# Transformer block with sigmoid-scan and differential attention heads and gated feed-forward

A Trainium2 kernel in Tile, and a series of changes to it. Each change is traced through the code, then its result is given.

The kernel projects the normalised input into heads, runs four groups of sigmoid-scan attention (`unit_sb`) and four of differential attention (`unit_diff`), then the output projection and a feed-forward stage over 22 weight pairs. Operands are split into high and low fp16 halves, and `mm3` adds three partial products into PSUM. The attention loop walks `plan` one unit at a time: `Ticks` queues later stages (`values`, `copy`, `power`, `store_high`, `store`) a fixed number of steps ahead, and each step runs its kinds in the order "ev", "", main, "mid", then the rest. Intermediate tiles come from pools with few slots per tag, so the code order of first writes and last reads has to fit those slot counts. Tile adds the semaphores between engines and DMA queues.

## The inputs

The reference program's inputs, by name, type and shape:

~~~text
x: float32 [1, 2048, 1024]
attn_norm_g: float32 [1, 1024]
w_in: float32 [1, 1024, 3072]
diff_q_norm_g: float32 [1, 64]
diff_k_norm_g: float32 [1, 64]
lambda_q1: float32 [1, 64]
lambda_k1: float32 [1, 64]
lambda_q2: float32 [1, 64]
lambda_k2: float32 [1, 64]
diff_subln_g: float32 [1, 128]
w_o: float32 [1, 1024, 1024]
ffn_norm_g: float32 [1, 1024]
w_gate: float32 [1, 1024, 2816]
w_up: float32 [1, 1024, 2816]
w_down: float32 [1, 2816, 1024]
~~~

## The kernel

This version passes the check below. Parts that the changes do not touch are left out, as marked.

~~~python
from contextlib import ExitStack
import concourse.bass as bass
import concourse.tile as tile
from concourse import mybir
from concourse._compat import with_exitstack
F32 = mybir.dt.float32
F16 = mybir.dt.float16
BF16 = mybir.dt.bfloat16
I32 = mybir.dt.int32
AF = mybir.ActivationFunctionType
ALU = mybir.AluOpType
AX = mybir.AxisListType
PSUM = bass.MemoryType.PSUM
S = 2048
D = 1024
KB = D // 128
NT = S // 128
HT = NT // 2
NC = S // 512
DFF = 2816
FB = DFF // 128
SBP = 4
NG = 8
OUT_SC = 2.0 ** -16
LAMBDA_INIT = 0.2
NORM_EPS = 1e-6
SUBLN_EPS = 1e-5
# ... lines 28 to 31 left out
    def at(self, d, fn, kind=""):
        self.due.setdefault(self.n + d, []).append((kind, fn))
    def run(self, kind):
        todo = self.due.pop(self.n, [])
        rest = [t for t in todo if kind is not None and t[0] != kind]
        if rest:
            self.due[self.n] = rest
        for k, fn in todo:
            if kind is None or k == kind:
                fn()
    def step(self):
        while self.n in self.due:
            self.run(None)
        self.n += 1
# ... lines 46 to 55 left out
):
# ... lines 57 to 68 left out
    const = ctx.enter_context(tc.tile_pool(name="const", bufs=1))
    sm = ctx.enter_context(tc.tile_pool(name="sm", bufs=1))
    clock = Ticks()
    def small(name, n=1, bufs=4, dt=F32):
        return sm.tile([128, n], dt, tag=name, name=name, bufs=bufs)
    def pow2_steps(dst, src):
        return [lambda: nc.vector.tensor_scalar(dst, src, 1e-30, None, ALU.max),
                lambda: nc.vector.tensor_scalar(dst.bitcast(I32), dst.bitcast(I32), 0x7F800000,
                                                None, ALU.bitwise_and)]
    def run_steps(steps):
        for fn in steps:
            fn()
# ... lines 81 to 84 left out
    def norm_scale(gt, isc, sc, exp, mx=None):
        if mx is None:
            mx = small("gmx", bufs=1)
        return [lambda: absmax(mx, gt),
                *pow2_steps(mx, mx),
                lambda: nc.vector.tensor_scalar(isc, mx, 2.0 ** -exp, None, ALU.mult),
                lambda: nc.vector.reciprocal(sc, isc),
                lambda: nc.vector.tensor_scalar(gt, gt, sc, None, ALU.mult)]
    def flat(ap):
        return ap.rearrange("p k c -> p (k c)")
    class Split:
        def __init__(self, raw, hi, lo, isw):
            self.a = raw, hi, lo, isw
        def peak(self):
# ... lines 99 to 103 left out
        def take(self):
            self.sw = small("wsw", bufs=3)
            nc.vector.tensor_scalar(self.sw, self.ps, 1e-30, None, ALU.max)
# ... lines 107 to 117 left out
        def high(self):
            raw, hi, _, _ = self.a
            nc.scalar.activation(hi, raw, AF.Copy, scale=self.sw)
        def low(self):
            raw, hi, lo, _ = self.a
            nc.vector.scalar_tensor_tensor(lo, raw, self.sw, hi, ALU.mult, ALU.subtract)
    pe = [0]
    def mm(ps, lhsT, rhs, start, stop):
        pe[0] += rhs.shape[-1] * (rhs.shape[-2] if len(rhs.shape) > 2 else 1)
        nc.tensor.matmul(ps, lhsT=lhsT, rhs=rhs, start=start, stop=stop)
    def mm3(ps, lh, ll, rh, rl, first, last):
        mm(ps, lh, rh, first, False)
        mm(ps, lh, rl, False, False)
        mm(ps, ll, rh, False, last)
    chain = []
    def big(fn, *a, **k):
        fn(*a, **k)
        if chain:
            chain.pop(0)()
# ... lines 137 to 146 left out
    def transpose_split(hn, hi, lo, i, ps_pool, tag, ident):
        t = (ps_pool(tag, KB * 128).rearrange("p (k n) -> p k n", k=KB) if callable(ps_pool)
             else ps_pool.tile([128, KB, 128], F32, tag=tag, name="tT"))
# ... lines 150 to 154 left out
    ones_b = const.tile([128, 128], BF16, name="ones_b")
    mhalf = const.tile([128, 16], F32, name="mhalf")
    rrow = const.tile([128, NG], F32, name="rrow")
# ... lines 158 to 160 left out
    hT_p = hT_x.enter_context(tc.tile_pool(name="hT", bufs=1, side="right"))
    kctx = ExitStack()
    wsp = ctx.enter_context(tc.tile_pool(name="wsp", bufs=6))
    wrp = ctx.enter_context(tc.tile_pool(name="wrp", bufs=1))
    qp = kctx.enter_context(tc.tile_pool(name="qp", bufs=4))
    iso = const.tile([128, 1], F32, name="iso")
    res, wos = {}, []
    def raw_tile():
        return wrp.tile([128, D], F32, tag="raw", name="raw")
    with ExitStack() as actx:
        ac = actx.enter_context(tc.tile_pool(name="ac", bufs=1))
        OWN = (3,)
        kp = actx.enter_context(tc.tile_pool(name="kp", bufs=8 - len(OWN)))
        vp = actx.enter_context(tc.tile_pool(name="vp", bufs=8 - len(OWN)))
        onp = actx.enter_context(tc.tile_pool(name="onp", bufs=2))
        mxp = actx.enter_context(tc.tile_pool(name="mxp", bufs=2))
        rgp = actx.enter_context(tc.tile_pool(name="rgp", bufs=1))
        psp = actx.enter_context(tc.tile_pool(name="psp", bufs=1, space=PSUM))
        psum = psp.tile([128, 8 * 512], F32, name="psum")
# ... lines 180 to 185 left out
        mode, turn = ["first"], {}
        def place(kind, w):
            if kind == "av1":
                turn[kind] = 128 - turn.get(kind, 0)
                n = turn[kind] + (3840 if turn["pj"] % 2 == 0 else 3328)
                return psum[:, n:n + w]
            ps = places[mode[0]][kind]
            n = turn[kind] = (turn.get(kind, -1) + 1) % len(ps)
            return psum[:, ps[n]:ps[n] + w]
        ident = onp.tile([128, 128], F32, tag="on", name="ident")
        nc.sync.dma_start(out=ident, in_=ident_in)
        h_hi = hT_p.tile([128, KB, S], F16, name="h_hi")
        h_lo = hT_p.tile([128, KB, S], F16, name="h_lo")
        sh = ac.tile([128, 1], F32, name="sh")
        ish = ac.tile([128, 1], F32, name="ish")
        ident_b = ac.tile([128, 128], BF16, name="ident_b")
        mask_b = ac.tile([128, 128], BF16, name="mask_b")
        mask_p = ac.tile([128, 2, 128], BF16, name="mask_p")
        nlam = ac.tile([128, 1], F32, name="nlam")
        lnk = ac.tile([128, 1], F32, name="lnk")
        qkg = ac.tile([128, 2, 64], F32, name="qkg")
        ds_sc = ac.tile([128, 1], F32, name="ds_sc")
        nds_sc = ac.tile([128, 1], F32, name="nds_sc")
        gsc = ac.tile([128, NG, 6], F32, name="gsc")
        class Ring:
            def __init__(self, name, n, shape, dt, pool=rgp):
                self.all = [pool.tile(shape, dt, tag=f"{name}{i}", name=name) for i in range(n)]
                self.free = list(self.all)
                self.last = []
            def take(self):
                keep = [not any(t is l for l in self.last) for t in self.free]
                return self.free.pop(keep.index(True) if True in keep else 0)
            def give(self, t):
                self.free.append(t)
# ... lines 220 to 223 left out
        mop = more_x.enter_context(tc.tile_pool(name="mop", bufs=1))
# ... lines 225 to 229 left out
        def settle():
            if not pools:
# ... lines 232 to 236 left out
                for name, bufs in (("csp", 1), ("stp", 2), ("rtp", 1)):
                    pools[name] = actx.enter_context(tc.tile_pool(name=name, bufs=bufs))
# ... lines 239 to 242 left out
        halves_free = []
        def transposed(wh, w):
            if not halves_free:
                t = wts.take()
                halves_free.extend((t[:, 0], t[:, 1]))
            wt = halves_free.pop(0)
            nc.sync.dma_start_transpose(
                out=wt[:, 0:w].rearrange("p (b q) -> p b q", q=128), in_=wh)
            return wt
# ... lines 252 to 255 left out
        def load_constants():
            nc.gpsimd.dma_start(out=mask_b, in_=mask_in[1])
            nc.sync.dma_start(out=mask_t, in_=mask_in[0])
            for i, l in enumerate((lambda_q1, lambda_k1, lambda_q2, lambda_k2)):
                nc.sync.dma_start(out=lam_t[:, i, :], in_=l.to_broadcast([128, 64]))
            nc.sync.dma_start(out=subg, in_=diff_subln_g.rearrange("o p -> p o"))
            nc.sync.dma_start(out=qkg[:, 0, :], in_=diff_q_norm_g.to_broadcast([128, 64]))
            nc.sync.dma_start(out=qkg[:, 1, :], in_=diff_k_norm_g.to_broadcast([128, 64]))
        def constants():
            nc.vector.tensor_copy(ident_b, ident)
            nc.vector.memset(mask_p[:, :, 64:128], -(2.0 ** 120))
            nc.vector.tensor_copy(mask_p[:, :, 0:64], mask_t.rearrange("p (n r) -> p r n", r=2))
            lam_s = small("lam_s", 2, bufs=1)
            for i in range(2):
                nc.vector.tensor_mul(lam_t[:, 2 * i, :], lam_t[:, 2 * i, :],
                                     lam_t[:, 2 * i + 1, :])
                nc.vector.reduce_sum(lam_s[:, i:i + 1], lam_t[:, 2 * i, :], axis=AX.X)
            clock.at(1, lambda: nc.scalar.activation(lam_s, lam_s, AF.Exp), "hi")
            clock.at(2, lambda: lambdas(lam_s))
            for h in range(4):
# ... lines 276 to 302 left out
        END, DONE = "end", "done"
        def prep(g, t, raw=None):
# ... lines 305 to 314 left out
            w2 = wsp.tile([128, 2, KB, 128], F16, tag="ws", name="ws")
# ... lines 316 to 320 left out
            def low():
                sp.low()
                wsl[g].append(w2)
                if t == 2:
                    group_scales(g)
# ... lines 326 to 343 left out
        def total(sp, then):
            totals.append((sp, then))
# ... lines 346 to 365 left out
        def prepare(g):
            enqueue(*[lambda t=t: prepare_one(g, t) for t in range(3)])
# ... lines 368 to 394 left out
        def wo_split(kk):
            raw = wo_load(kk)
            if kk < 6:
                w = wsp.tile([128, 2, KB, 128], F16, tag="ws", name="ws")
                w = w.rearrange("p u k c -> p u (k c)")
            else:
                w = qp.tile([128, 2, 2, 512], F16, tag="q", name="q")
                w = w.rearrange("p u m n -> p u (m n)")
            sc = wo_sc[:, kk:kk + 1]
            def high():
                nc.scalar.activation(w[:, 0], raw, AF.Copy, scale=sc)
            def low():
                nc.vector.scalar_tensor_tensor(w[:, 1], raw, sc, w[:, 0], ALU.mult, ALU.subtract)
                wos.append(w)
                prepared()
            clock.at(2, high, "hi")
            clock.at(3, low)
        def weights(g):
            while len(wsl.get(g, ())) < 3:
                if totals:
                    yield from bank_totals()
                else:
                    yield END
        def halved(ps, hi, lo):
            nc.scalar.activation(hi, ps, AF.Copy, scale=OUT_SC)
            nc.vector.scalar_tensor_tensor(lo, ps, OUT_SC, hi, ALU.mult, ALU.subtract)
        def by_parity(k):
            return k.rearrange("p (r n) -> p r n", r=2)
        def project_sb(c, g):
            cs = slice(c * 512, (c + 1) * 512)
            q = qp.tile([128, 2, 2, 512], F16, tag="q", name="q")[:, 0]
            k = kp.tile([128, 2, 512], F16, tag="k", name="k")
            v = vp.tile([128, 4, 2, 128], F16, tag="v", name="v")
# ... lines 428 to 461 left out
        def project_diff(c, g):
            q = qp.tile([128, 2, 2, 512], F16, tag="q", name="q")
            k = kp.tile([128, 2, 512], F16, tag="k", name="k")
            v = vp.tile([128, 4, 2, 128], F16, tag="v", name="v")
# ... lines 466 to 474 left out
            st = pools["stp"].tile([128, 2, 4, 2, 64], F32, tag="st", name="st")
# ... lines 476 to 508 left out
            def squares():
                r["cs"] = pools["csp"].tile([128, 2, 4, 32], F32, tag="cs", name="cs")
                for n, tab in enumerate((cos_in, sin_in)):
                    nc.sync.dma_start(out=r["cs"][:, n], in_=tab.rearrange(
                        "(i p) f -> p i f", p=128)[:, c * 4:c * 4 + 4, :])
                r["rt"] = pools["rtp"].tile([128, 1024], F32, tag="rt", name="rt")
                r["tmp"] = r["rt"][:, 0:1024].rearrange("p (t j m d) -> p t j m d", t=2, j=4, m=2)
                nc.gpsimd.tensor_mul(r["tmp"].rearrange("p t j m d -> p (t j m) d"), x3, x3)
# ... lines 517 to 542 left out
            def high():
                n2 = r["rt"].bitcast(F16)
                r["n"] = n2[:, 0:1024], n2[:, 1024:2048]
                r["nk"], r["nq"] = (halves(a) for a in r["n"])
                nc.scalar.copy(r["nq"][:, :, :, 0, :], xq)
                nc.scalar.copy(r["nk"][:, :, :, 0, :], xk)
            def low():
                nk, nq = r["nk"], r["nq"]
                nc.gpsimd.tensor_sub(nq[:, :, :, 1, :], xq, nq[:, :, :, 0, :])
                nc.vector.tensor_sub(nk[:, :, :, 1, :], xk, nk[:, :, :, 0, :])
            def turned(dst, n):
                nc.sync.dma_start_transpose(
                    out=dst.rearrange("p m (j n) -> p (m j) n", j=4), in_=n)
# ... lines 556 to 582 left out
        def store_mix(g, t0, n, st):
            nc.sync.dma_start(out=mix_d[g, :, :, t0:t0 + n], in_=st[:, :, 0:n])
# ... lines 585 to 592 left out
        def unit_sb(g, s, c, a, cx, step):
            cd, o = s // 2, (s % 2) * 256
            diag = c == cd
            W = o + 256 if diag else 512
            u = {}
            P = W // 2
            KW = W // 128
            def scores():
                need(g, cd)
                q, k = qkv[g][cd][0], qkv[g][c][1]
                z = u["z"] = place("z", 1024).rearrange("p (h n) -> p h n", h=2)
                qs = slice(o + a * 128, o + a * 128 + 128)
                zs = [z[:, h, 0:W].rearrange("p (r n) -> p r n", r=2) for h in range(2)]
                for j, (x, y) in enumerate(((0, 0), (0, 1), (1, 0))):
                    pe[0] -= W
                    for h in range(2):
                        hs = slice(h * 64, h * 64 + 64)
                        mm(zs[h], q[hs, x, qs], by_parity(k[hs, y])[:, :, 0:P], j == 0,
                           j == 2 and not diag)
                if diag:
                    n = 128 - 64 * a
                    for h in range(2):
                        mm(zs[h][:, :, P - n:P], ident_b, mask_p[:, :, 0:n], False, True)
            def main():
                z, sc = u["z"], scl[g]
                if not gps:
                    gps.extend((pps.take(), pps.take()))
                if a == 0:
                    gps.reverse()
                if g == SBP - 1 and s == 0:
                    retire()
                gp = gps[0].rearrange("p (a h n) -> p a h n", a=2, h=2)[:, a]
                bt = pps.take()
                be = bt[:, 0:2 * W].rearrange("p (h n) -> p h n", h=2)
                nc.scalar.activation(be, z[:, :, 0:W], AF.Sigmoid, scale=sc[:, 0:1])
                nc.scalar.activation(gp[:, :, 0:P], z[:, :, 0:P], AF.Sigmoid, scale=sc[:, 1:2])
                nc.scalar.activation(z[:, :, P:W], z[:, :, P:W], AF.Sigmoid, scale=sc[:, 1:2])
                for h in range(2):
                    ga = gp[:, h, 0:P][:, ::-1]
                    nc.vector.tensor_tensor_scan(
                        ga, ga, z[:, h, P:W][:, ::-1],
                        2.0 ** 14 if diag else cx[a][:, h, 0:1], ALU.mult, ALU.mult)
                nc.vector.tensor_mul(be[:, :, 0:P], be[:, :, 0:P], z[:, :, P:W])
                clock.run("low")
                if diag:
                    nc.vector.memset(gp[:, :, P:P + 1], 2.0 ** 14)
                else:
                    nc.vector.tensor_reduce(gp[:, :, P], cx[a][:, :, 0:1], axis=AX.X, op=ALU.max)
                cx[a] = gp
                b4 = be.rearrange("p h (r n) -> p h r n", r=2)
                nc.gpsimd.tensor_mul(b4, b4, gp[:, :, 1:P + 1].rearrange(
                    "p h (r n) -> p h r n", r=1).to_broadcast([128, 2, 2, P]))
                n = 2 * W
                b2 = be.rearrange("p h n -> p (h n)")
                def turned(w, y):
                    if a == 0:
                        step[y] = wts.take()
                    nc.sync.dma_start_transpose(out=blocks(y)[:, 0:2 * KW, a, :], in_=w)
                def high():
                    wh = u["wh"] = whs.take()
                    nc.scalar.copy(wh[:, 0:n], b2)
                    turned(wh[:, 0:n], 0)
                def low():
                    wl = whs.take()
                    nc.vector.tensor_sub(wl[:, 0:n], b2, u["wh"][:, 0:n])
                    turned(wl[:, 0:n], 1)
                    whs.give(u["wh"])
                    whs.give(wl)
                    pps.give(bt)
                clock.at(2, high, "hi")
                clock.at(3, low, "low")
                if a == 1:
                    clock.at(6 if g < SBP - 1 else 5, values, "")
            def blocks(y):
                return flat(step[y]).rearrange("p (b a q) -> p b a q", a=2, q=128)
            def values():
                if diag:
                    cx["acc"] = place("av", 256)
                acc, v = cx["acc"], qkv[g][c][2]
                for kb in range(KW):
                    vb = kb % (P // 128) * 2 + kb // (P // 128)
                    for j, (x, y) in enumerate(((0, 0), (0, 1), (1, 0))):
                        pe[0] -= 256
                        for h in range(2):
                            hs = slice(h * 64, h * 64 + 64)
                            mm(acc[hs, :], v[:, vb, x, hs],
                               blocks(y)[:, h * KW + kb].rearrange("p a q -> p (a q)"),
                               diag and kb == 0 and j == 0, c == 0 and kb == KW - 1 and j == 2)
                for y in range(2):
                    wts.give(step[y])
                if c == 0:
                    clock.at(2, store, "")
            def store():
                st = mxp.tile([128, 2, 256], F16, tag="mx", name="mxs")
                nc.scalar.activation(st[:, 0, :], cx["acc"], AF.Copy, scale=2.0 ** -14)
                nc.vector.scalar_tensor_tensor(st[:, 1, :], cx["acc"], 2.0 ** -14, st[:, 0, :],
                                               ALU.mult, ALU.subtract)
                clock.at(1, lambda: store_mix(g, s * 256, 256, st))
            return scores, None, main, W, 3 * W + 3 * W + (384 if diag else 0)
        def units_diff(g):
            for i in range(NT):
                L = (i + 1) * 128
                cx = {"p": {}, "chunks": [(b, min(L, b + 1024)) for b in range(0, L, 1024)]}
                for m in (1, 0):
                    for j in range(len(cx["chunks"])):
                        yield unit_diff(g, i, m, j, cx)
        def unit_diff(g, i, m, j, cx):
            L = (i + 1) * 128
            chunks = cx["chunks"]
            b, e = chunks[j]
            n = len(chunks)
            u = {}
            def scores():
                need(g, i // 4)
                q = qkv[g][i // 4][0]
                iq = slice((i % 4) * 128, (i % 4 + 1) * 128)
                z = u["z"] = place("z", 1024)
                for o in range(b, e, 512):
                    W = min(512, e - o)
                    k = qkv[g][o // 512][1]
                    last = o + W == L
                    zz = z[:, o - b:o - b + W]
                    for y in range(2):
                        mm(zz, q[:, y, m, iq], k[:, m, 0:W], y == 0, y == 1 and not last)
                    if last:
                        mm(z[:, L - 128 - b:L - b], ident_b, mask_b, False, True)
            def front():
                if m == 1 and j == 0:
                    cx["mx"] = small("mx", 6, bufs=3)
# ... lines 722 to 730 left out
            def main():
                mx, nb, su = cx["mx"], cx["nb"], cx["su"]
                jj = 2 * j + m
                if j == 0:
                    top = mx[:, m:m + 1] if n == 1 else mx[:, 4 + m:5 + m]
                    nc.scalar.activation(nb[:, m:m + 1], top, AF.Identity, scale=nds_sc, bias=lnk)
                while gps:
                    pps.give(gps.pop())
                cx["t", m, j] = pps.take()
                pt = cx["t", m, j][:, 0:e - b]
                nc.scalar.activation(pt, u["z"][:, 0:e - b], AF.Exp, scale=ds_sc,
                                     bias=nb[:, m:m + 1], accum_out=su[:, jj:jj + 1])
                cx["p"][m, j] = pt
                if m == 0 and j == n - 1:
                    clock.at(1, coefs, "ev")
                    for jc in range(n - 1, -1, -1):
                        clock.at(2 + n - jc, lambda jc=jc: mix(jc))
                        clock.at(3 + n - jc, lambda jc=jc: high(jc), "hi")
                        clock.at(4 + n - jc, lambda jc=jc: low(jc))
                    clock.at(7 + n, values, "mid")
                    clock.at(8 + n, copy, "")
                    clock.at(9 + n, power)
                    clock.at(10 + n, store_high, "hi")
                    clock.at(11 + n, store, "")
            def coefs():
                su, cf = cx["su"], cx["cf"]
                steps = []
                su0, su1 = su[:, 0:1], su[:, 1:2]
                if n == 2:
                    steps.append(lambda: nc.vector.tensor_reduce(
                        su[:, 4:6], su[:, 0:4].rearrange("p (j m) -> p m j", m=2), axis=AX.X,
                        op=ALU.add))
                    su0, su1 = su[:, 4:5], su[:, 5:6]
                steps += [lambda: nc.vector.reciprocal(cf[:, 0:1], su1),
                          lambda: nc.vector.tensor_scalar(cf[:, 1:2], cf[:, 0:1], su0, nlam,
                                                          ALU.mult, ALU.mult)]
                def eps():
                    nc.gpsimd.tensor_scalar(cf[:, 2:3], su0, su0, scl[g][:, 2:3],
                                            ALU.mult, ALU.mult)
                clock.at(1, eps, "hi")
                chain.extend(steps)
            def mix(jc):
                flush()
                p0, p1 = cx["p"][0, jc], cx["p"][1, jc]
                big(nc.vector.scalar_tensor_tensor, p0, p1, cx["cf"][:, 1:2], p0, ALU.mult, ALU.add)
                pps.give(cx["t", 1, jc])
            def high(jc):
                p0 = cx["p"][0, jc]
                w = p0.shape[-1]
                cx["th", jc] = whs.take()
                wh = cx["wh", jc] = cx["th", jc][:, 0:w]
                nc.scalar.copy(wh, p0)
                cx["wt", jc] = [transposed(wh, w)]
            def low(jc):
                p0, wh = cx["p"][0, jc], cx["wh", jc]
                w = p0.shape[-1]
                tl = whs.take()
                wl = tl[:, 0:w]
                big(nc.vector.tensor_sub, wl, p0, wh)
                cx["wt", jc].append(transposed(wl, w))
                for ring, t in ((whs, cx["th", jc]), (whs, tl), (pps, cx["t", 0, jc])):
                    ring.give(t)
            def values():
                acc = cx["acc"] = place("av1", 128)
                for jc in range(n - 1, -1, -1):
                    b0, e0 = chunks[jc]
                    w, wt = e0 - b0, cx["wt", jc]
# ... lines 798 to 806 left out
            def copy():
                on = cx["on"] = onp.tile([128, 128], F32, tag="on", name="on")
                nc.scalar.copy(on, cx["acc"])
                ss = cx["ss"] = small("oss", bufs=4)
                nc.scalar.activation(cx["acc"], cx["acc"], AF.Square, accum_out=ss)
            def power():
                ss = cx["ss"]
                nc.gpsimd.tensor_scalar(ss, ss, 2.0 ** -22 / 128, cx["cf"][:, 2:3], ALU.mult,
                                        ALU.add)
                rsqrt(ss, ss)
            def store_high():
                on, ss = cx["on"], cx["ss"]
                st = mxp.tile([128, 2, 256], F16, tag="mx", name="mxs")
                cx["oh"] = st.rearrange("p a (u d) -> p a u d", u=2)
                nc.scalar.activation(cx["oh"][:, 0, 0, :], on, AF.Copy, scale=ss)
            def store():
                on, ss = cx["on"], cx["ss"]
                oh, st = cx["oh"][:, 0], cx["oh"][:, 1]
                nc.vector.scalar_tensor_tensor(oh[:, 1, :], on, ss, oh[:, 0, :], ALU.mult,
                                               ALU.subtract)
                nc.sync.dma_start_transpose(out=st, in_=oh.rearrange("p u d -> p (u d)"))
                clock.at(1, lambda: store_mix(g, i * 128, 128, st))
            return scores, front, main, (e - b) + (0.35 * L if m == 0 and j == n - 1 else 0), (
                2 * (e - b) + (3 * L if m == 0 and j == n - 1 else 0))
        def own(g):
            return (2, 3) if g < SBP else OWN
        def other(g):
            return () if g + 1 == NG else tuple(range(4 - len(own(g + 1))))
        def filler(g):
            if g == 0:
# ... lines 837 to 850 left out
        def output_sb():
            rp = res["x"] = ExitStack()
            acc_p = rp.enter_context(tc.tile_pool(name="acc", bufs=1, side="right"))
            accs = res["acc"] = [acc_p.tile([128, HT, D], F32, tag=n, name=n)
# ... lines 855 to 857 left out
            def load(i):
                if i % 2 == 0:
                    mt = mts[i // 2] = pools["stp"].tile([128, SBP, 2, 256], F16, tag="st", name="mt")
# ... lines 861 to 893 left out
        def need(g, c):
            while c not in qkv[g]:
                next(fills[g], None)
                tick()
# ... lines 898 to 911 left out
        for t in range(3):
            load_x(t + 1)
            q = qp.tile([128, 2, 2, 512], F16, tag="q", name="raw0")
# ... lines 915 to 963 left out
        PROJ = 3 * KB * 512 * 3
        for g in range(NG):
            us = list((units_sb if g < SBP else units_diff)(g))
            tot = sum(u[3] for u in us[:-4])
            fill = PROJ * len(own(g) + other(g)) + (D * 3 * SBP * NT if g == NG - 1 else 0)
            work = sum(u[4] for u in us) + fill
            first = 10 if g < SBP else 16
            done = 0.0
            for n, (scores, front, main, w, _) in enumerate(us):
                done += w
                plan.append((g, scores, front, main, work * min(1, done / tot),
                             PROJ * min(1, max(0, n - 2) / 11 if g == NG - 1 else (n + 1) / first)))
            fills[g] = filler(g)
        base, fbase, g0 = pe[0], 0, 0
        filled = [0]
        def fill_next(g):
            p0 = pe[0]
            r = next(fills[g], DONE)
            filled[0] += pe[0] - p0
            return r
        ahead = [0]
        def look_ahead(n):
            while ahead[0] < len(plan):
                g = plan[ahead[0]][0]
                if ahead[0] > n + (1 if g < SBP else 2):
                    break
                if g > 0 and ahead[0] > 0 and plan[ahead[0] - 1][0] != g:
                    for _ in fills[g - 1]:
                        tick()
                plan[ahead[0]][1]()
                ahead[0] += 1
        mode[0] = "sb"
        look_ahead(-1)
        since = 0
        for n, (g, scores, front, main, goal, due) in enumerate(plan):
            if g != g0:
                base, fbase, g0, since = pe[0], filled[0], g, 0
            since += 1
            if g == SBP and since in (9, 12):
                mode[0] = "leave" if since == 9 else "diff"
            clock.run("ev")
            if front is not None and (n == 0 or plan[n - 1][0] != g):
                front()
            if n + 1 < len(plan) and plan[n + 1][0] == g and plan[n + 1][2] is not None:
                plan[n + 1][2]()
            for kind in ("", "main", "mid", None):
                main() if kind == "main" else clock.run(kind)
            def short():
                return pe[0] - base < goal or filled[0] - fbase < due
            look_ahead(n)
            if g == NG - 1 and since == 18:
                late[0] = True
            left = 1 if g + 1 < NG else 2
            while left and short() and (n + 2 >= len(plan) or plan[n + 2][0] == g):
                more = fill_next(g)
                if more is DONE:
                    break
                left -= more == END
            clock.step()
# ... lines 1023 to 1030 left out
    HC = D // 2
    ORDER = (1, 2, 6, 5, 7, 4, 3)
    t_p = ctx.enter_context(tc.tile_pool(name="tp", bufs=1, side="right"))
    tq = {k: t_p.tile([128, 2, KB // 2, HC], F16, tag=f"t{k}", name=f"t{k}") for k in ORDER}
    fst = t_p.tile([128, FB // 2, 8], F32, tag="fst", name="fst")
    sh2 = t_p.tile([128, 1], F32, tag="sh2", name="sh2")
    ish2 = t_p.tile([128, 1], F32, tag="ish2", name="ish2")
    spare = accs[1].rearrange("p i d -> p (i d)")
    raws = [spare[:, c:c + 2 * D].rearrange("p (k c) -> p k c", k=KB) for c in (0, 4 * D)]
    J = FB // 2
    def tiny(name, n=1, bufs=1, dt=F32):
        return t_p.tile([128, n], dt, tag=name, name=name, bufs=bufs)
    class Pair:
# ... lines 1044 to 1049 left out
        def tile(self, n):
            self.w[n] = wsp.tile([128, 2, KB, 128], F16, tag="ws", name="fs")
            return self.w[n]
        def peak(self, m):
# ... lines 1054 to 1056 left out
            sq = self.tile(m).rearrange("p m k c -> p (m k c)").bitcast(BF16)
# ... lines 1058 to 1069 left out
        def scales(self):
# ... lines 1071 to 1075 left out
            nc.vector.reciprocal(st[:, 0:2], st[:, 6:8])
            nc.vector.tensor_scalar(st[:, 6:8], st[:, 6:8], ish2, None, ALU.mult)
        def bound(self):
            fs = self.fs = tiny("ffs", 12, bufs=3)
            nc.vector.tensor_scalar(fs[:, 0:4], self.st[:, 2:6], ish2, ish2, ALU.mult, ALU.mult)
            nc.gpsimd.tensor_tensor(fs[:, 0:4], fs[:, 0:4], mhalf[:, 0:4], op=ALU.pow)
        def factors(self):
            fs = self.fs
            nc.vector.reciprocal(fs[:, 0:4], fs[:, 0:4])
            b = fs[:, 0:4].rearrange("p (f m) -> p f m", f=2)
            nc.vector.tensor_mul(fs[:, 4:6], b[:, :, 0], b[:, :, 1])
            run_steps(pow2_steps(fs[:, 4:6], fs[:, 4:6]))
            nc.vector.tensor_scalar(fs[:, 4:6], fs[:, 4:6], D * 2.0 ** (16 - 12), None, ALU.mult)
            nc.vector.reciprocal(fs[:, 6:8], fs[:, 4:6])
            nc.vector.tensor_scalar(fs[:, 8:10], fs[:, 6:8], self.st[:, 7:8], None, ALU.mult)
        def sums(self, n):
            a11, a12, a21, a22 = ([raw[:, k:k + 4, c:c + 128] for raw in raws]
                                  for k, c in ((0, 0), (4, 0), (0, 128), (4, 128)))
            s1 = [res["s1"][:, m] for m in range(2)]
            eng = nc.gpsimd if self.p or self.j else nc.vector
            for x, y, z, op in (((s1, a21, a22, eng.tensor_add),
                                 (a21, a11, a21, eng.tensor_sub)) if n == 0 else
                                ((a11, s1, a11, eng.tensor_sub),
                                 (a12, a12, a11, eng.tensor_sub))):
                for m in range(2):
                    op(x[m], y[m], z[m])
        def split(self, n):
            k = ORDER[n]
            w = self.w[n] if n in self.w else self.tile(n)
            for m in range(2):
                raw = raws[m]
                src = (res["s1"][:, m] if k == 5 else
                       raw[:, (4 if k in (2, 3, 4) else 0):(8 if k in (2, 3, 4) else 4),
                           (128 if k in (4, 7) else 0):(256 if k in (4, 7) else 128)])
                sw = self.st[:, m:m + 1]
                nc.scalar.activation(w[:, m, 0:4], src, AF.Copy, scale=sw)
                nc.vector.scalar_tensor_tensor(w[:, m, 4:8], src, sw, w[:, m, 0:4], ALU.mult,
                                               ALU.subtract)
# ... lines 1114 to 1126 left out
    pw_p = ctx.enter_context(tc.tile_pool(name="pw", bufs=7, space=PSUM))
    pm_p = ctx.enter_context(tc.tile_pool(name="pm", bufs=1, space=PSUM))
    def work():
        return pw_p.tile([128, 512], F32, tag="pw", name="pw")
    def pm():
        return pm_p.tile([128, 512], F32, tag="pm", name="pm")
    res["s1"] = t_p.tile([128, 2, KB // 2, 128], F32, tag="s1", name="s1")
    first = Pair(0, 0)
    g2 = raw_tile()
    def normalised(i, x, hn, rs):
        if i < HT and i % HT >= HT // 2:
            nc.vector.scalar_tensor_tensor(hn, x, rs, g2, ALU.mult, ALU.mult)
        else:
            nc.scalar.activation(hn, x, AF.Copy, scale=rs)
            nc.gpsimd.tensor_mul(hn, hn, g2)
    def split_b(hh, k, src, a):
        nc.scalar.copy(hh[:, 0, :], src)
        def low():
            nc.vector.tensor_sub(hh[:, 1, :], src, hh[:, 0, :])
            h2 = hh.rearrange("p u d -> p (u d)")
            if a < HT:
                t = tq[k].rearrange("p u k t -> p (u k) t")
                nc.sync.dma_start_transpose(out=t[:, :, a * 128:a * 128 + 128], in_=h2)
            else:
                nc.sync.dma_start(out=h_d[k - 1, a - HT], in_=h2)
        clock.at(0, low, "lo")
# ... lines 1153 to 1155 left out
    with ExitStack() as octx:
        mt_p = octx.enter_context(tc.tile_pool(name="mt", bufs=4))
        ot_p = octx.enter_context(tc.tile_pool(name="ot", bufs=4))
        tt_p = octx.enter_context(tc.tile_pool(name="tt", bufs=2))
        hhs = [qp.tile([128, 2, 2, 512], F16, tag="q", name="hh") for _ in range(2)]
# ... lines 1161 to 1164 left out
        def load_o(i):
            mt = mts[i // 2] = mt_p.tile([128, NG - SBP, 2, 256], F16, tag="mt", name="mt")
            for u in range(2):
                nc.sync.dma_start(
                    out=mt[:, :, u, :],
                    in_=mix_d[SBP:NG, :, u, i * 128:i * 128 + 256].rearrange("g p t -> p g t"))
        load_o(8)
        load_o(12)
        nc.sync.dma_start(out=g2, in_=ffn_norm_g.to_broadcast([128, D]))
        load_o(0)
        load_o(4)
        run_steps(norm_scale(g2, ish2, sh2, 7))
        def after(i, pss):
            row = accs[i // HT][:, i % HT, :]
            for n in range(2):
                ns = slice(n * 512, (n + 1) * 512)
                nc.vector.scalar_tensor_tensor(row[:, ns], pss[n], iso, row[:, ns],
                                               ALU.mult, ALU.add)
            if i >= HT:
                nc.sync.dma_start(out=x_d[i - HT], in_=row)
                return
            hn = hns[i] = ot_p.tile([128, D], F32, tag="ot", name="hn2")
            rs = norm_rstd(row, hn)
            clock.at(1, lambda: normalised(i, row, hn, rs))
            if i >= HT // 2:
                clock.at(2, lambda: combine(i - HT // 2, i), "hi")
        def combine(a, b):
            b11, b21 = hns[a][:, 0:HC], hns[a][:, HC:D]
            b12, b22 = hns[b][:, 0:HC], hns[b][:, HC:D]
            t1 = tt_p.tile([128, HC], F32, tag="tt", name="t1")
            t2 = tt_p.tile([128, HC], F32, tag="tt", name="t2")
# ... lines 1196 to 1198 left out
            def split(k, src):
                split_b(slots[used[0] % 4], k, src, a)
                used[0] += 1
            def rest():
                nc.gpsimd.tensor_sub(b21, b21, t2)
                for k, src in ((5, t1), (6, t2), (7, b12), (4, b21)):
                    split(k, src)
            for k, src in ((1, b11), (2, b21), (3, b22)):
                split(k, src)
            clock.at(1, rest, "hi")
        for t, i in enumerate(tokens):
            mt = mts[i // 2]
            ms = slice((i % 2) * 128, (i % 2 + 1) * 128)
            pss = []
            for n in range(2):
                ps = work()
                ns = slice(n * 512, (n + 1) * 512)
                for kk in range(NG - SBP):
# ... lines 1217 to 1226 left out
            if 4 <= r < 13:
                clock.at(0, lambda r=r: first.prepare(r), "hi" if r > 7 else "lo")
            if r == 8:
                clock.at(0, lambda: first.total(pm()), "hi")
            if r == 10:
                clock.at(0, first.bound, "hi")
                clock.at(1, first.factors, "lo")
            clock.step()
        run_all()
        clock.step()
        assert not clock.due
    kctx.close()
    with ExitStack() as fctx:
        at_p = fctx.enter_context(tc.tile_pool(name="at", bufs=2))
        bg_p = fctx.enter_context(tc.tile_pool(name="bg", bufs=2))
        sc_p = fctx.enter_context(tc.tile_pool(name="sc", bufs=6))
        cc_p = fctx.enter_context(tc.tile_pool(name="cc", bufs=6))
# ... lines 1244 to 1249 left out
        def copies(y):
            s = [sc_p.tile([128, HC], F32, tag="sc", name="sc") for _ in range(2)]
# ... lines 1252 to 1257 left out
        def cell(pr, f, h, s, y):
            cs = slice(h * HC, (h + 1) * HC)
            at = pr.at
            g = cc_p.tile([128, HC], F32, tag="cc", name="cg")
            u = cc_p.tile([128, HC], F32, tag="cc", name="cu")
# ... lines 1263 to 1272 left out
        def product(pr, n):
            k = ORDER[n]
            w, t = pr.w.pop(n), tq[k]
            if k == 1:
                pr.at = at_p.tile([128, 2, 2, 2 * HC], F16, tag="at", name="at")
# ... lines 1278 to 1302 left out
        def down_load(pr):
            nc.sync.dma_start(out=dr, in_=w_d_r[:, 2 * pr.j:2 * pr.j + 2, :])
        def down_prepare(pr, r, dst):
            if r == 0:
                for f in range(2):
                    nc.vector.tensor_scalar(dr[:, f, :], dr[:, f, :], pr.fs[:, 4 + f:5 + f], None,
                                            ALU.mult)
            elif r == 1:
                pr.isd = tiny("isd", bufs=2)
                pr.sp = Split(flat(dr), flat(dst[:, 0]), flat(dst[:, 1]), pr.isd)
                pr.sp.peak()
            elif r == 2:
                pr.sp.total(pm()[:, 0:1])
                pr.sp.scale()
            elif r == 3:
                pr.dd = dst
                pr.sp.high()
                pr.sp.low()
        def down(pr, q):
            for i in (2 * q, 2 * q + 1):
# ... lines 1323 to 1333 left out
                if pr.j == J - 1:
                    def store(i=i):
                        nc.sync.dma_start(out=outr[pr.p * HT + i], in_=acc[:, i, :])
                        if pr.p == 0:
                            nc.sync.dma_start(out=acc[:, i, :], in_=x_d[i])
                    clock.at(0, store)
        def second_half(q):
            a, b = HT + q, HT + HT // 2 + q
            x, rs = {}, {}
            def load():
                for i in (a, b):
                    x[i] = bg_p.tile([128, D], F32, tag="hn", name="hn2")
                    nc.sync.dma_start(out=x[i], in_=x_d[i - HT])
            def hh():
                return bg_p.tile([128, 2, HC], F16, tag="hh", name="hh")
            def norms(i):
                rs[i] = norm_rstd(x[i], hh().rearrange("p u d -> p (u d)").bitcast(BF16))
            def sums():
                b11, b21, b12, b22 = blocks()
                nc.gpsimd.tensor_sub(b22, b22, b12)
                nc.gpsimd.tensor_sub(b12, b12, b11)
                nc.gpsimd.tensor_add(b11, b22, b11)
                nc.gpsimd.tensor_sub(b21, b21, b11)
            def blocks():
                return [x[i][:, c:c + HC] for i in (a, b) for c in (0, HC)]
            def split(k, n):
                split_b(hh(), k, blocks()[n], a)
# ... lines 1361 to 1367 left out
        for P, pr in enumerate(pairs):
            prev = pairs[P - 1] if P else None
            nxt = pairs[P + 1] if P + 1 < len(pairs) else None
            for r in range(11):
# ... lines 1372 to 1381 left out
                if r + ahead == 9 and nxt:
                    clock.at(0, nxt.bound)
                    clock.at(1, nxt.factors)
                if r == (7 if nxt else 4):
                    clock.at(0, lambda: down_load(pr))
                if not nxt and r >= 6 and r < 10:
                    clock.at(0, lambda: down_prepare(pr, r - 6, dd_last))
                if P and later:
                    step = later.pop(0)
                    if step:
                        clock.at(0, step)
# ... lines 1393 to 1410 left out
_INS = ['x', 'attn_norm_g', 'w_in', 'diff_q_norm_g', 'diff_k_norm_g', 'lambda_q1', 'lambda_k1',
        'lambda_q2', 'lambda_k2', 'diff_subln_g', 'w_o', 'ffn_norm_g', 'w_gate', 'w_up', 'w_down']
_OUTS = [((1, 2048, 1024), 'float32')]
# ... lines 1414 to 1423 left out
def kernel(**inputs):
# ... lines 1425 to 1433 left out
    for name, a in data.items():
        a = _np.ascontiguousarray(a)
        arrays[f"in_{name}_dram"] = a
        args.append(nc.dram_tensor(f"in_{name}_dram", a.shape, _mybir.dt.from_np(a.dtype), kind="ExternalInput").ap())
    for i, (shape, dtype) in enumerate(_OUTS):
        dt = _mybir.dt.from_np(_np.dtype(dtype))
        args.append(nc.dram_tensor(f"out_{i}_dram", shape, dt, kind="ExternalOutput").ap())
# ... lines 1441 to 1445 left out
~~~

## The check

Each version is built for the chip and then run in the instruction-level simulator with its race detector on. The run must end, and the outputs must be finite and agree with the reference within bounds. A version can fail by a data race (a PSUM bank conflict among them), a semaphore race, a deadlock, NaN or inf, wrong values, a read of memory that it has not written, or a refusal by the build. The simulator fills memory that was never written with NaN and refuses most reads of bytes that still belong to an earlier tile. Tile gives a tile its slot at its first write; tiles of one tag take their slots in the order in which the code first writes them, while other ready work may be reordered; a deadlock over slots is found when the kernel is built.

## Change 1, to the kernel above

~~~diff
--- before.py
+++ after.py
@@ -1173,6 +1173,7 @@
         nc.sync.dma_start(out=g2, in_=ffn_norm_g.to_broadcast([128, D]))
         load_o(0)
         load_o(4)
+        nc.sync.dma_start(out=ident, in_=ident_in)
         run_steps(norm_scale(g2, ish2, sh2, 7))
         def after(i, pss):
             row = accs[i // HT][:, i % HT, :]
~~~

The change adds one DMA that loads `ident_in` into `ident` again, after the `load_o` calls of the output stage. Two things are to be checked: whether `ident` still holds its slot of tag `on` in `onp` when this DMA writes it, and whether the bytes it writes belong to no tile of the pools opened after `actx` closed, such as `mt`, `ot` and `tt`.

`ident = onp.tile([128, 128], F32, tag="on", name="ident")` takes one of the two slots of tag `on`. The only other printed user of the tag is `copy` in `unit_diff`. The new DMA is an access to `ident` on `nc.sync`, behind the `store_mix` DMAs of every row, so `ident` keeps its slot through all differential rows and those rows share one slot.

For rows 0 and 1, `n` is 1 and their `m == 0` mains run at steps t and t+2. `copy` of row 0 runs at t+9 and takes the free slot. `copy` of row 1 runs at t+11 with kind "". `store_high` of row 0 is also due at t+11, but as "hi", after it; `store` follows at t+12. Row 1's `copy` waits for row 0's slot, which waits for `store_high` and `store`. `store_high` stands behind that `copy` on ScalarE, which issues its instructions in the written order under `tc.manual_schedule()`.

`onp` closes with `actx`, so the DMA's bytes raise a second question. The slot circle stops the build before any byte moves.

Verdict: it deadlocks.

Result: the version deadlocked.

~~~text
DeadlockException: Deadlock detected!
Tile on_9458 (needed by I-9459, InstTensorCopy from kernel.py::809) is waiting for a slot of tag 'on' (without tag= or offset=, a tile's tag is its name) of pool 'onp' (bufs=2); all of that tag's slots are held by ident_108, on_9393.
If the tiles on a line above must be live at the same time, raise bufs= for their tag or give some of them another tag.
  line 1442, in kernel: with _tile.TileContext(nc) as tc:
~~~

## Change 2, to the kernel above

~~~diff
--- before.py
+++ after.py
@@ -200,7 +200,7 @@
         ish = ac.tile([128, 1], F32, name="ish")
         ident_b = ac.tile([128, 128], BF16, name="ident_b")
         mask_b = ac.tile([128, 128], BF16, name="mask_b")
-        mask_p = ac.tile([128, 2, 128], BF16, name="mask_p")
+        mask_p = ac.tile([128, 2, 64], BF16, name="mask_p")
         nlam = ac.tile([128, 1], F32, name="nlam")
         lnk = ac.tile([128, 1], F32, name="lnk")
         qkg = ac.tile([128, 2, 64], F32, name="qkg")
@@ -263,8 +263,7 @@
             nc.sync.dma_start(out=qkg[:, 1, :], in_=diff_k_norm_g.to_broadcast([128, 64]))
         def constants():
             nc.vector.tensor_copy(ident_b, ident)
-            nc.vector.memset(mask_p[:, :, 64:128], -(2.0 ** 120))
-            nc.vector.tensor_copy(mask_p[:, :, 0:64], mask_t.rearrange("p (n r) -> p r n", r=2))
+            nc.vector.tensor_copy(mask_p, mask_t.rearrange("p (n r) -> p r n", r=2))
             lam_s = small("lam_s", 2, bufs=1)
             for i in range(2):
                 nc.vector.tensor_mul(lam_t[:, 2 * i, :], lam_t[:, 2 * i, :],
@@ -593,10 +592,11 @@
         def unit_sb(g, s, c, a, cx, step):
             cd, o = s // 2, (s % 2) * 256
             diag = c == cd
-            W = o + 256 if diag else 512
+            KW = (o + 256 if diag else 512) // 128
+            PA = 64 * KW
+            P = PA - 64 if diag and a == 0 else PA
+            W = 2 * P
             u = {}
-            P = W // 2
-            KW = W // 128
             def scores():
                 need(g, cd)
                 q, k = qkv[g][cd][0], qkv[g][c][1]
@@ -610,9 +610,8 @@
                         mm(zs[h], q[hs, x, qs], by_parity(k[hs, y])[:, :, 0:P], j == 0,
                            j == 2 and not diag)
                 if diag:
-                    n = 128 - 64 * a
                     for h in range(2):
-                        mm(zs[h][:, :, P - n:P], ident_b, mask_p[:, :, 0:n], False, True)
+                        mm(zs[h][:, :, P - 64:P], ident_b, mask_p, False, True)
             def main():
                 z, sc = u["z"], scl[g]
                 if not gps:
@@ -642,20 +641,26 @@
                 b4 = be.rearrange("p h (r n) -> p h r n", r=2)
                 nc.gpsimd.tensor_mul(b4, b4, gp[:, :, 1:P + 1].rearrange(
                     "p h (r n) -> p h r n", r=1).to_broadcast([128, 2, 2, P]))
-                n = 2 * W
-                b2 = be.rearrange("p h n -> p (h n)")
+                b3 = be.rearrange("p h (r n) -> p (h r) n", r=2)
+                def pairs(w):
+                    return w[:, 0:256 * KW].rearrange("p (b n) -> p b n", b=4)
                 def turned(w, y):
                     if a == 0:
                         step[y] = wts.take()
-                    nc.sync.dma_start_transpose(out=blocks(y)[:, 0:2 * KW, a, :], in_=w)
+                    nc.sync.dma_start_transpose(out=blocks(y)[:, 0:2 * KW, a, :],
+                                                in_=w[:, 0:256 * KW])
                 def high():
                     wh = u["wh"] = whs.take()
-                    nc.scalar.copy(wh[:, 0:n], b2)
-                    turned(wh[:, 0:n], 0)
+                    if P < PA:
+                        nc.gpsimd.memset(pairs(wh)[:, :, P:PA], 0.0)
+                    nc.scalar.copy(pairs(wh)[:, :, 0:P], b3)
+                    turned(wh, 0)
                 def low():
                     wl = whs.take()
-                    nc.vector.tensor_sub(wl[:, 0:n], b2, u["wh"][:, 0:n])
-                    turned(wl[:, 0:n], 1)
+                    if P < PA:
+                        nc.vector.memset(pairs(wl)[:, :, P:PA], 0.0)
+                    nc.vector.tensor_sub(pairs(wl)[:, :, 0:P], b3, pairs(u["wh"])[:, :, 0:P])
+                    turned(wl, 1)
                     whs.give(u["wh"])
                     whs.give(wl)
                     pps.give(bt)
@@ -670,7 +675,7 @@
                     cx["acc"] = place("av", 256)
                 acc, v = cx["acc"], qkv[g][c][2]
                 for kb in range(KW):
-                    vb = kb % (P // 128) * 2 + kb // (P // 128)
+                    vb = kb % (PA // 128) * 2 + kb // (PA // 128)
                     for j, (x, y) in enumerate(((0, 0), (0, 1), (1, 0))):
                         pe[0] -= 256
                         for h in range(2):
@@ -688,7 +693,7 @@
                 nc.vector.scalar_tensor_tensor(st[:, 1, :], cx["acc"], 2.0 ** -14, st[:, 0, :],
                                                ALU.mult, ALU.subtract)
                 clock.at(1, lambda: store_mix(g, s * 256, 256, st))
-            return scores, None, main, W, 3 * W + 3 * W + (384 if diag else 0)
+            return scores, None, main, W, 3 * W + 384 * KW + (256 if diag else 0)
         def units_diff(g):
             for i in range(NT):
                 L = (i + 1) * 128
@@ -749,9 +754,9 @@
                         clock.at(4 + n - jc, lambda jc=jc: low(jc))
                     clock.at(7 + n, values, "mid")
                     clock.at(8 + n, copy, "")
-                    clock.at(9 + n, power)
-                    clock.at(10 + n, store_high, "hi")
-                    clock.at(11 + n, store, "")
+                    clock.at(10 + n, power)
+                    clock.at(11 + n, store_high, "hi")
+                    clock.at(12 + n, store, "")
             def coefs():
                 su, cf = cx["su"], cx["cf"]
                 steps = []
~~~

The change drops 64 fully masked columns per parity from the diagonal `a == 0` units, pads the transposed halves with zeros, and runs `power`, `store_high` and `store` one step later. Two things are to be checked: whether every column of `wh` and `wl` that the transposes read is written, in the block order `values` expects, and whether the slots of `on`, `oss` and `cf` suffice for the later reads.

`pairs(w)` cuts `256 * KW` columns into four blocks of `PA = 64 * KW`. The copy and the subtraction write `0:P` of each block, and the memsets write `P:PA` when `P < PA`, so the transposes read only written columns. Block `h * KW + kb` still holds head `h`, and `vb` now divides by `PA // 128`, which matches the padded width.

Tag `on` has two slots (`bufs=2`). Let row 15 of a group, with `n` = 2, run its last main at step T. The next group's rows 0 and 1, with `n` = 1, run theirs at T+2 and T+4. Their `copy` calls fall at T+10, T+11 and T+13. Row 15 now has `store_high` at T+13 and `store` at T+14; row 0 has `store` at T+15.

At T+13 the "" kind runs before "hi", so row 1's `copy` wants a third slot while rows 15 and 0 hold both. Row 15's slot waits for its `store_high`, a "hi" item behind that `copy` on ScalarE, which issues its instructions in the written order under `tc.manual_schedule()`, and for the `store` after it. `oss` has four slots for three live tiles and is not the limit. Neither `on` slot can be freed.

Verdict: it deadlocks.

Result: the version deadlocked.

~~~text
DeadlockException: Deadlock detected!
Tile on_12060 (needed by I-12061, InstTensorCopy from kernel.py::814) is waiting for a slot of tag 'on' (without tag= or offset=, a tile's tag is its name) of pool 'onp' (bufs=2); all of that tag's slots are held by on_11949, on_11992.
If the tiles on a line above must be live at the same time, raise bufs= for their tag or give some of them another tag.
  line 1446, in kernel: with _tile.TileContext(nc) as tc:
~~~

## Change 3, to the kernel above

~~~diff
--- before.py
+++ after.py
@@ -786,7 +786,10 @@
                 w = p0.shape[-1]
                 tl = whs.take()
                 wl = tl[:, 0:w]
-                big(nc.vector.tensor_sub, wl, p0, wh)
+                if jc == 0 and n == 2:
+                    nc.gpsimd.tensor_sub(wl, p0, wh)
+                else:
+                    big(nc.vector.tensor_sub, wl, p0, wh)
                 cx["wt", jc].append(transposed(wl, w))
                 for ring, t in ((whs, cx["th", jc]), (whs, tl), (pps, cx["t", 0, jc])):
                     ring.give(t)
@@ -1033,6 +1036,9 @@
     t_p = ctx.enter_context(tc.tile_pool(name="tp", bufs=1, side="right"))
     tq = {k: t_p.tile([128, 2, KB // 2, HC], F16, tag=f"t{k}", name=f"t{k}") for k in ORDER}
     fst = t_p.tile([128, FB // 2, 8], F32, tag="fst", name="fst")
+    ident = t_p.tile([128, 128], F32, tag="id", name="ident2")
+    nrm2 = t_p.tile([128, 2, 2, HT], F32, tag="nrm2", name="nrm2")
+    hmax = t_p.tile([128, 2], F32, tag="hmax", name="hmax")
     sh2 = t_p.tile([128, 1], F32, tag="sh2", name="sh2")
     ish2 = t_p.tile([128, 1], F32, tag="ish2", name="ish2")
     spare = accs[1].rearrange("p i d -> p (i d)")
@@ -1077,7 +1083,9 @@
             nc.vector.tensor_scalar(st[:, 6:8], st[:, 6:8], ish2, None, ALU.mult)
         def bound(self):
             fs = self.fs = tiny("ffs", 12, bufs=3)
-            nc.vector.tensor_scalar(fs[:, 0:4], self.st[:, 2:6], ish2, ish2, ALU.mult, ALU.mult)
+            nc.vector.tensor_scalar(fs[:, 0:4], self.st[:, 2:6], hmax[:, self.p:self.p + 1], ish2,
+                                    ALU.mult, ALU.mult)
+            nc.vector.tensor_scalar(fs[:, 0:4], fs[:, 0:4], ish2, None, ALU.mult)
             nc.gpsimd.tensor_tensor(fs[:, 0:4], fs[:, 0:4], mhalf[:, 0:4], op=ALU.pow)
         def factors(self):
             fs = self.fs
@@ -1085,7 +1093,7 @@
             b = fs[:, 0:4].rearrange("p (f m) -> p f m", f=2)
             nc.vector.tensor_mul(fs[:, 4:6], b[:, :, 0], b[:, :, 1])
             run_steps(pow2_steps(fs[:, 4:6], fs[:, 4:6]))
-            nc.vector.tensor_scalar(fs[:, 4:6], fs[:, 4:6], D * 2.0 ** (16 - 12), None, ALU.mult)
+            nc.vector.tensor_scalar(fs[:, 4:6], fs[:, 4:6], 2.0 ** -12, None, ALU.mult)
             nc.vector.reciprocal(fs[:, 6:8], fs[:, 4:6])
             nc.vector.tensor_scalar(fs[:, 8:10], fs[:, 6:8], self.st[:, 7:8], None, ALU.mult)
         def sums(self, n):
@@ -1139,6 +1147,11 @@
         else:
             nc.scalar.activation(hn, x, AF.Copy, scale=rs)
             nc.gpsimd.tensor_mul(hn, hn, g2)
+        def squares():
+            for n in range(2):
+                nc.scalar.activation(work(), hn[:, n * HC:(n + 1) * HC], AF.Square,
+                                     accum_out=nrm2[:, i // HT, n, i % HT:i % HT + 1])
+        clock.at(1, squares, "hi")
     def split_b(hh, k, src, a):
         nc.scalar.copy(hh[:, 0, :], src)
         def low():
@@ -1173,6 +1186,7 @@
         nc.sync.dma_start(out=g2, in_=ffn_norm_g.to_broadcast([128, D]))
         load_o(0)
         load_o(4)
+        nc.sync.dma_start(out=ident, in_=ident_in)
         run_steps(norm_scale(g2, ish2, sh2, 7))
         def after(i, pss):
             row = accs[i // HT][:, i % HT, :]
@@ -1206,6 +1220,14 @@
             for k, src in ((1, b11), (2, b21), (3, b22)):
                 split(k, src)
             clock.at(1, rest, "hi")
+        def row_bound(p, ps):
+            hm, hb = tiny("hm"), tiny("hb", 128)
+            nr = nrm2[:, p]
+            nc.vector.tensor_add(nr[:, 0], nr[:, 0], nr[:, 1])
+            nc.vector.reduce_max(hm, nr[:, 0], axis=AX.X)
+            nc.vector.tensor_copy(hb, hm.to_broadcast([128, 128]))
+            nc.tensor.transpose(ps, hb, ident)
+            nc.vector.reduce_max(hmax[:, p:p + 1], ps, axis=AX.X)
         for t, i in enumerate(tokens):
             mt = mts[i // 2]
             ms = slice((i % 2) * 128, (i % 2 + 1) * 128)
@@ -1386,6 +1408,13 @@
                     clock.at(0, lambda: down_load(pr))
                 if not nxt and r >= 6 and r < 10:
                     clock.at(0, lambda: down_prepare(pr, r - 6, dd_last))
+                if P in (0, 8) and r == 1:
+                    def bound():
+                        row_bound(P // 8, pm()[:, 0:128])
+                        if P == 0:
+                            pr.bound()
+                            pr.factors()
+                    clock.at(0, bound)
                 if P and later:
                     step = later.pop(0)
                     if step:
~~~

The change moves one subtraction to GpSimd and scales the feed-forward factors by a measured row-norm bound, `hmax`, built from `squares` and `row_bound`. Two things are to be checked: whether every `bound` call, from the output-projection loop onward, reads a column of `hmax` that `row_bound` has already written, and whether `squares` reads each `hn` before `combine` or `sums` overwrites part of it.

The only write to `hmax` is `nc.vector.reduce_max(hmax[:, p:p + 1], ps, axis=AX.X)` in `row_bound`. Its one caller sits in the pair loop under `if P in (0, 8) and r == 1`, after `kctx.close()`. The token loop before it keeps `if r == 10:` with `clock.at(0, first.bound, "hi")`, and `bound` now passes `hmax[:, self.p:self.p + 1]` to its first `tensor_scalar`.

So the first read of `hmax` comes a whole stage before its first write. Tile finds no earlier writer of `hmax` to make the read wait for. `hmax` lies in `tp`, opened after `actx` closed, on bytes that may still belong to an attention-stage tile such as the `mt` that `output_sb` takes from `pools["stp"]`. The later `pr.bound()` at `P == 0` takes a fresh `ffs` tile, but the early read has already been made.

`squares` and `combine` fall due at the same step as "hi", and `rest` subtracts into `b21` one step later. What `squares` sums reaches only `nrm2`, which `row_bound` reads later. The unwritten `hmax` column is read first, and the simulator refuses it.

Verdict: it reads memory that it has not written, or goes out of bounds.

Result: the version read memory that it had not written, or went out of bounds.

~~~text
RuntimeError: Attempt to read data for sbuf tensor hmax_19122 (id: 864) accessed memory that's potentially conflicting with
  - mt_18695 (line 863, id: 844)
~~~
